# A change to a kernel

A Trainium2 kernel in raw Bass. Each change is traced through the code before it is run; then its result is given, and at the end why.

## The inputs

From the reference program:

~~~python
D_MODEL = 1024
BATCH = 1
SEQ = 512
DEPTH = 1
FOURIER_GROUPS = 4
FOURIER_WIDTH = D_MODEL // 2
FOURIER_GROUP_DIM = FOURIER_WIDTH // FOURIER_GROUPS
MLA_HEADS = 8
QK_NOPE_DIM = 64
QK_ROPE_DIM = 32
V_HEAD_DIM = (D_MODEL // 2) // MLA_HEADS
Q_LORA_RANK = 384
KV_LORA_RANK = 256
Q_BLOCK = 128
ROPE_THETA = 10000.0
D_FF = 2816
NORM_EPS = 1e-6
N_ADA = 9
W_IN_COLS = FOURIER_WIDTH + Q_LORA_RANK + KV_LORA_RANK + QK_ROPE_DIM + 2 * D_MODEL
SPLIT_1 = FOURIER_WIDTH
SPLIT_2 = SPLIT_1 + Q_LORA_RANK
SPLIT_3 = SPLIT_2 + KV_LORA_RANK
SPLIT_4 = SPLIT_3 + QK_ROPE_DIM
HEAD_DIM = 64
NSA_HEADS = 8
NSA_KV = 2
DSA_HEADS = 8
IDX_HEADS = 4
IDX_DIM = 64
CMP_LEN = 32
CMP_STRIDE = 16
CMP_HIDDEN = 2 * HEAD_DIM
SLC_LEN = 64
SLC_TOPN = 16
WIN = 512
DSA_TOPK = 256
D_FF_2 = 4 * D_MODEL
D_MIX = (NSA_HEADS + DSA_HEADS) * HEAD_DIM
EPS = 1e-6
SLC_Q_BLOCK = 16
NEG = -1e30
NSA_COLS = [NSA_HEADS * HEAD_DIM] + [NSA_KV * HEAD_DIM] * 6 + [NSA_HEADS * 3]
D_IN = sum(IN_COLS)
def setup_inputs(seed=0):
    out = dict(first_inputs(seed))
    for name, value in second_inputs(seed + 1).items():
        if name != "x":
            out[name + "_2"] = value
    return out
def setup_inputs(seed=0):
    import zlib
    import numpy as np
    out = dict(_drawn_inputs(seed))
    spreads = {}
    factors = {'ada_b': 4.127,
     'ffn1_norm': 8.0,
     'mix_norm': 8.0,
     'q_norm': 8.0,
     'w_q_up': 8.0,
     'kv_norm': 8.0,
     'w_kv_up': 4.817,
     'w_mla_out': 4.517,
     'ffn2_norm': 8.0,
     'b_ada_2': 3.469,
     'g_pre_mix_2': 4.467,
     'g_post_mix_2': 8.0,
     'g_pre_ffn_2': 8.0,
     'g_post_ffn_2': 8.0,
     'cmp_pe_k_2': 8.0,
     'cmp_pe_v_2': 56.514,
     'cmp_w1_k_2': 3.105,
     'cmp_w2_k_2': 3.165}
    for name, (base, spread) in spreads.items():
        noise = np.random.default_rng([zlib.crc32(name.encode()), seed]).standard_normal(out[name].shape)
        drawn = base * np.exp(spread * noise) if base else spread * noise
        out[name] = __import__('jax').numpy.asarray(drawn.astype(out[name].dtype))
    for name, factor in factors.items():
        out[name] = (out[name] * factor).astype(out[name].dtype)
    return out
~~~

## The kernel

This version passes the check below. Parts that the changes do not touch are left out, as marked.

~~~python
from contextlib import ExitStack
import numpy as np
import concourse.bass as bass
from concourse import mybir
F32 = mybir.dt.float32
F32R = mybir.dt.float32r
I32 = mybir.dt.int32
ALU = mybir.AluOpType
ACT = mybir.ActivationFunctionType
AX = mybir.AxisListType.X
P = 128
D = 1024
T = 512
NC = D // P
NQ = T // P
# ... lines 16 to 28 left out
START = 3
SLOT = 2048
# ... lines 31 to 44 left out
W_QUP = W_FO + 2
W_KVUP = W_QUP + 2
W_GATE = W_KVUP + 1
W_MLA = W_GATE + 8
W_OUT = W_MLA + 2
W_FFN2 = W_OUT + 4
W_IN2 = W_FFN2 + FFN_TILES
W_CMP = W_IN2 + 11
W_OUT2 = W_CMP + 4
W_FFN3 = W_OUT2 + 4
N_TILES = W_FFN3 + 32
# ... lines 56 to 62 stand in the diff
V_ADA2, V_PREMIX, V_POSTMIX, V_PREFFN, V_POSTFFN = 128, 176, 184, 192, 200
V_PE = 256
A_FFN1, A_MIX, A_FFN2, A_PREMIX, A_POSTMIX, A_PREFFN, A_POSTFFN, A_G1, A_G3 = range(0, 72, 8)
X_INIT, X_F1A, X_F1B, X_MIX, X_F2A, X_F2B, X_FINAL, X_ATT, X_END = range(0, 72, 8)
def constants():
    k = np.zeros((P, K_COLS), np.float32)
    k[:, K_ID:K_ID + P] = np.eye(P)
    for d0 in range(0, P, 64):
        for m in range(32):
            k[d0 + m + 32, K_R64 + d0 + m] = -1
            k[d0 + m, K_R64 + d0 + m + 32] = 1
# ... lines 74 to 93 left out
def build(nc, a, out, debug=None):
# ... lines 95 to 97 left out
    def place(name, shape, dt=F32, at=None):
        n = 4 * int(np.prod(shape[1:]))
        if at is None:
# ... lines 101 to 103 left out
    def sem(name):
        return ctx.enter_context(nc.semaphore(name))
    raw = place("raw", [P, 2, SLOT])
    w_hi = place("w_hi", [P, 2, SLOT], F32R)
    w_lo = place("w_lo", [P, 2, SLOT], F32R)
    xT = place("xT", [P, NC, T])
    h_hi = place("h_hi", [P, NC, T], F32R)
    h_lo = place("h_lo", [P, NC, T], F32R)
    kst = place("kst", [P, K_COLS])
    ones = place("ones", [P, P])
    vec = place("vec", [P, 320])
    mod = place("mod", [P, 120])
    fac = place("fac", [P, 72])
    cT = place("cT", [P, 2, NC])
# ... lines 118 to 130 left out
    x_nat = place("x_nat", [P, NQ, D], at=at(0))
# ... lines 132 to 136 left out
    ada = place("ada", [P, 2, NC, 256], at=at(68))
    ada_sum = place("ada_sum", [P, 2, 256], at=at(84))
# ... lines 139 to 185 left out
    vc = place("vc", [P, T + CMP_STRIDE], at=at(78.25))
    qi = place("qi", [P, 2, T], at=at(80.5))
    ki = place("ki", [P, T], at=at(84.5))
    relu = place("relu", [P, 2, T], at=at(86.5))
    small2 = place("small2", [P, 64], at=at(90.5))
    y2 = place("y2", [P, NC, T], at=at(64))
    small1 = place("small1", [P, 64], at=at(90))
    sg3 = place("sg3", [P, 4, T], at=at(80))
    o_nat = place("o_nat", [P, NQ, D], at=at(0))
    pos1 = place("pos1", [P, T], I32, at=at(44))
# ... lines 196 to 206 stand in the diff
    ada_summed, ada_mm, mod_read, fac_ready = sem("ada_summed"), sem("ada_mm"), sem("mod_read"), sem("fac_ready")
    dve_step, act_step, pool_step = sem("dve_step"), sem("act_step"), sem("pool_step")
    x_ready, y_ready = sem("x_ready"), sem("y_ready")
    n_sq, n_acc, n_sum, n_std, n_rb = (sem(f"norm_{s}") for s in ("sq", "acc", "sum", "std", "rb"))
    l_sq, l_acc, l_sum, l_std, l_rb = (sem(f"lat_{s}") for s in ("sq", "acc", "sum", "std", "rb"))
    h_t, h_hi_done, h_lo_done = sem("h_t"), sem("h_hi_done"), sem("h_lo_done")
    l_t, l_hi_done, l_lo_done = sem("l_t"), sem("l_hi_done"), sem("l_lo_done")
    ffn = [{s: sem(f"ffn{i}_{s}") for s in ("silu", "hid")} for i in (1, 2)]
    f3 = {s: sem(f"ffn3_{s}") for s in ("relu", "sq", "hid")}
    win_mm, win_hi, win_free = sem("win_mm"), sem("win_hi"), sem("win_free")
    ang, tab_ready, sin_done = sem("ang"), sem("tab_ready"), sem("sin_done")
    rp_mm, rp_raw, rp_rot, rp_out = sem("rp_mm"), sem("rp_raw"), sem("rp_rot"), sem("rp_out")
    kv_mm, kv_ev, kr_copied = sem("kv_mm"), sem("kv_ev"), sem("kr_copied")
    at_s, at_nm, at_exp, at_tr, at_ev, at_pv, at_o, at_sum, at_pt = (sem(f"at_{s}") for s in ("s", "nm", "exp", "tr", "ev", "pv", "o", "sum", "pt"))
    o_hi_done, o_lo_done = sem("o_hi_done"), sem("o_lo_done")
    gate_mm, gate_done, yb_mm, yb_read, yb_sum, yb_hi, yb_lo = (
        sem(s) for s in ("gate_mm", "gate_done", "yb_mm", "yb_read", "yb_sum", "yb_hi", "yb_lo"))
    wo_mm = sem("wo_mm")
    nat_mm, nat_sig, nat_ev = sem("nat_mm"), sem("nat_sig"), sem("nat_ev")
    ix_mm, ix_relu, ix_acc, score_ready = sem("ix_mm"), sem("ix_relu"), sem("ix_acc"), sem("score_ready")
    vc_ev, blk_t, blk_hi_done, blk_lo_done = sem("vc_ev"), sem("blk_t"), sem("blk_hi_done"), sem("blk_lo_done")
    cm_o, cm_o_ev = sem("cmp_o"), sem("cmp_o_ev")
    cm_hid, cm_hid_ev, blk_clear = sem("cm_hid"), sem("cm_hid_ev"), sem("blk_clear")
    cm_gelu, cm_kv, cm_kv_ev = sem("cm_gelu"), sem("cm_kv"), sem("cm_kv_ev")
    cm_s, cm_sub, cm_exp, cm_p, cm_tr, cm_ev = (sem(f"cmp_{s}") for s in ("s", "sub", "exp", "p", "tr", "ev"))
    out_tr, out_ev, out_done = sem("out_tr"), sem("out_ev"), sem("out_done")
    wo2_mm = sem("wo2_mm")
    ident = kst[:, K_ID:K_ID + P]
# ... lines 235 to 237 left out
    def tile_plan():
# ... lines 239 to 242 left out
        for j, (c0, n) in enumerate(((IN_Q, 256), (IN_Q + 256, 256), (IN_KV + P, P + ROPE_1), (0, 256), (256, 256))):
# ... lines 244 to 256 left out
        def parts(*names):
            loads, c = [], 0
            for name, n in names:
                first = I2[name] if isinstance(name, str) else I2[name[0]] + name[1]
# ... lines 261 to 270 left out
        for j, name in enumerate(("ks", "kw")):
# ... lines 272 to 274 left out
        for j, name in enumerate(("cmp_w1_k_2", "cmp_w1_v_2")):
# ... lines 276 to 286 left out
    def slot(t, n, kc, cols):
        return t[:, n % 2, 0:kc * cols].rearrange("p (k c) -> p k c", c=cols)
    def ffn_tiles(i):
        w = (W_FFN1, W_FFN2)[i]
        gate_w, up_w, down_w = (w2d(a[f"ffn{i + 1}_w_{s}"]) for s in ("gate", "up", "down"))
        halves, it0 = [], 0
        for iters in ITERS:
            halves.append((w, it0, iters))
            w += 2 * iters + 8
            it0 += iters
        return halves, gate_w, up_w, down_w
    def signal(ins, s, i, per, tiles=1):
        ins.then_inc(tile_used, tiles) if i % per == per - 1 else ins.then_inc(s, 1)
    def wait_product(eng, s, i, per, n0, tiles=1, before=0):
        if i % per == per - 1:
            eng.wait_ge(tile_used, n0 + (i // per + 1) * tiles)
        else:
            eng.wait_ge(s, before + i // per * (per - 1) + i % per + 1)
    ROT2 = [(W_IN2 + j, c) for j in (0, 1, 4, 5) for c in (0, 1)] + [(W_IN2 + 6, 0)]
    ROT2 += [(W_IN2 + j, c) for j in (7, 8, 9, 10) for c in (0, 1)]
    def wait_rot2(eng, i):
        if ROT2[i][1]:
            eng.wait_ge(tile_used, ROT2[i][0] + 1)
        else:
# ... lines 311 to 319 stand in the diff
        def load_ada(s):
            w, c = ada_rows(s)
            if s >= 2:
                sp.wait_ge(ada_summed, s - 1)
            sp.dma_start(ada[:, s % 2], w[:, :, c:c + 256]).then_inc(ada_in[s % 2], 16)
        def load_tile(n):
            loads, kc, cols = plan[n]
            sp.wait_ge(split_done, n - 1)
            for src, c0, m, p0 in loads:
                sp.dma_start(slot(raw, n, kc, cols)[p0:p0 + src.shape[0], :, c0:c0 + m], src).then_inc(raw_in[n % 2], 16)
        def load_gu(n0, i, w, it0, u, first=False):
            if not first:
                sp.wait_ge(split_done, n0 + 2 * i + u - 1)
            src = w[:, :, bass.ds((i + it0) * 256, 256)]
            sp.dma_start(slot(raw, n0 + u, NC, 256), src).then_inc(raw_in[(n0 + u) % 2], 16)
        def load_down(n0, w, k0, kc, j, u):
            n = n0 + 2 * j + u
            sp.wait_ge(split_done, n - 1)
            sp.dma_start(slot(raw, n, kc, 256), w[:, k0 + u * kc:k0 + u * kc + kc, 256 * j:256 * j + 256]).then_inc(raw_in[n % 2], 16)
        for i in range(2):
            halves, gate_w, up_w, down_w = ffn_tiles(i)
            for half, (n0, it0, iters) in enumerate(halves):
# ... lines 342 to 351 stand in the diff
                with sp.Fori(i0, iters) as it:
                    for u, w in enumerate((gate_w, up_w)):
                        load_gu(n0, it, w, it0, u)
                    for u in range(2):
                        s = s0 + u
                        w, c = ada_rows(s)
                        sp.wait_ge(ada_summed, it * 2 + (s - 1))
                        sp.dma_start(ada[:, s % 2], w[:, :, bass.ds(it * 512 + c, 256)]).then_inc(ada_in[s % 2], 16)
                kc = iters
                for j in range(4):
                    for u in range(2):
                        load_down(n0 + 2 * iters, down_w, 2 * it0, kc, j, u)
                    if i == 0 and j % 2 == 0:
                        for u in range(2):
                            load_ada(s0 + 2 * iters + j + u)
# ... lines 367 to 369 left out
            else:
                for n in range(W_IN2, W_FFN3):
                    load_tile(n)
                    if n == W_CMP:
                        for j, name in enumerate(("cmp_w2_k_2", "cmp_w2_k_2", "cmp_w2_v_2")):
                            sp.wait_ge(split_done, n)
                            sp.dma_start(w2sb[:, j, :], a[name].rearrange("o p d -> p (o d)")).then_inc(w2_in, 16)
        up_w, down_w = w2d(a["w_up_2"]), w2d(a["w_down_2"])
        for half in range(2):
            n0 = W_FFN3 + 16 * half
            with sp.Fori(0, 4) as it:
                for u in range(2):
                    sp.wait_ge(split_done, it * 2 + (n0 + u - 1))
                    src = up_w[:, :, bass.ds(it * 512 + (2048 * half + 256 * u), 256)]
                    sp.dma_start(slot(raw, n0 + u, NC, 256), src).then_inc(raw_in[(n0 + u) % 2], 16)
# ... lines 385 to 387 left out
        for m in range(NC):
            sp.wait_ge(out_ev, m + 1)
            sp.dma_start(out.rearrange("o (c p) d -> p (o c) d", p=P)[:, :, P * m:P * m + P],
                         o_nat[:, :, P * m:P * m + P]).then_inc(out_done, 16)
        sp.wait_ge(out_done, 16 * NC)
    @block.gpsimd
    def _(pool):
        def split(n, kc, cols, i=0, per=0, first=False, rows=P):
# ... lines 396 to 398 left out
            if not first:
                pool.wait_ge(tile_used, i * per + (n - 1))
            pool.tensor_tensor(hi[:, 0:8], src[:, 0:8], ones[:, 0:8], ALU.mult)
            hi_rest, src_rest = hi[:, 8:size], src[:, 8:size]
            pool.tensor_scalar(hi_rest, src_rest, 1.0, 1.0, ALU.mult, ALU.mult).then_inc(hi_done, 1)
            pool.wait_ge(hi_done, i * per + (n + 1))
            pool.tensor_tensor(lo, src, hi.bitcast(F32), ALU.subtract).then_inc(split_done, 1)
# ... lines 406 to 421 left out
        for half in range(2):
# ... lines 423 to 472 left out
    def _(pe):
        def mm3(o, wh, wl, xh, xl, start, stop):
            pe.matmul(o, wh, xh, start=start, stop=False)
            pe.matmul(o, wh, xl, start=False, stop=False)
            return pe.matmul(o, wl, xh, start=False, stop=stop)
        def group(o, n, kc, cols, c0, m, xh, xl, k0=0, start=True, stop=True):
            wh, wl = slot(w_hi, n, kc, cols), slot(w_lo, n, kc, cols)
            for k in range(kc):
                last = mm3(o, wh[:, k, c0:c0 + m], wl[:, k, c0:c0 + m], xh[:, k0 + k], xl[:, k0 + k],
                           start and k == 0, stop and k == kc - 1)
            return last
        def pair_of_groups(banks, n, h_ready, first_done=None):
            wh, wl = slot(w_hi, n, NC, 256), slot(w_lo, n, NC, 256)
            for k in range(NC):
                pe.wait_ge(h_lo_done, h_ready + k + 1)
                for m in range(2):
                    c = slice(P * m, P * m + P)
                    last = mm3(ps[:, banks[m]], wh[:, k, c], wl[:, k, c], h_hi[:, k], h_lo[:, k], k == 0, k == NC - 1)
                    if first_done is not None and k == NC - 1 and m == 0:
                        last.then_inc(first_done, 1)
            return last
        def norm_sum(i):
            pe.wait_ge(n_acc, 8 * i + 8)
            if i:
                pe.wait_ge(n_std, i)
            pe.matmul(ps[:, B_NORM], ones[:], sq_sum[:], start=True, stop=True).then_inc(n_sum, 1)
        def ada_mm_step(s, i=0, per=0, col=None):
            pe.wait_ge(ada_summed, i * per + (s + 1))
            for half in range(2):
                c = 2 * s + half
# ... lines 503 to 511 stand in the diff
                last = pe.transpose(ps[:, m % 4, P * c:P * c + P], x_nat[:, c, P * m:P * m + P], ident)
            last.then_inc(x_tr, 1)
        pe.wait_ge(vec_in, 16 * N_VEC)
        pe.transpose(ps[:, B_NORM2, 0:109], vnat[0:109, 0, :], ident[0:109, 0:109])
        pe.transpose(ps[:, B_NORM2, 128:208], vnat[0:80, 1, :], ident[0:80, 0:80])
        for j in range(2):
# ... lines 518 to 545 stand in the diff
                        pe.wait_ge(x_ready, jj * 4 + (x0 + 2 * jo - 2))
                        for u in range(2):
                            n = n1 + 2 * jo + u
                            pe.wait_ge(split_done, jj * 4 + (n + 1))
                            pe.wait_ge(f["hid"], 2 * it0 + iters * (u + 1) + START)
                            for m in range(2):
                                last = group(ps[:, 2 * jo + m], n, iters, 256, P * m, P, g_hi, g_lo,
                                             k0=iters * u, start=u == 0, stop=u == 1)
                            last.then_inc(tile_used, 1)
                    if i == 0:
                        for u in range(2):
                            ada_mm_step(s0 + 2 * iters + u, jj, 2)
        run_ffn(0)
        norm_sum(1)
# ... lines 560 to 564 left out
        for j, outs in enumerate((((0, P), (P, P)), ((0, P), (P, P)), ((0, P), (64, QK)), ((0, P), (P, P)), ((0, P), (P, P)))):
            n = W_MIX + j
            pe.wait_ge(split_done, n + 1)
            if j == 0:
                signal(pair_of_groups((0, 1), n, 8, win_mm), win_mm, 1, 2)
                g = 2
                continue
            for c0, m in outs:
                last = win_group(g, n, NC, plan[n][2], c0, m, h_hi, h_lo)
                signal(last, win_mm, g, 2)
                g += 1
        for i, (b, s) in enumerate(((B_NORM, sq_sum), (B_NORM2, sq_sum2))):
            pe.wait_ge(l_acc, (3, 5)[i])
            pe.matmul(ps[:, b], ones[:], s[:], start=True, stop=True).then_inc(l_sum, 1)
        n = W_DFT_D
        pe.wait_ge(split_done, n + 1)
        ch, cl = slot(w_hi, n, 1, 256)[:, 0], slot(w_lo, n, 1, 256)[:, 0]
# ... lines 582 to 592 left out
        for j in range(2):
            pe.wait_ge(split_done, W_DFT_S + j + 1)
# ... lines 595 to 603 left out
        for j in range(2):
            n = W_FO + j
            pe.wait_ge(split_done, n + 1)
# ... lines 607 to 618 left out
        for r in range(10):
            if 1 <= r <= 8:
                h = r - 1
                if h % 4 == 0:
                    pe.wait_ge(split_done, W_QUP + h // 4 + 1)
# ... lines 624 to 629 left out
        pe.wait_ge(split_done, n + 1)
# ... lines 631 to 644 left out
        def attention(att):
# ... lines 646 to 674 left out
            def turn_pair(u):
                pair = finished_pair(att, u)
# ... lines 677 to 683 left out
                if pair:
                    pe.wait_ge(o_lo_done, att["c0"] + pair)
# ... lines 686 to 702 left out
        for i in range(16):
            n = W_GATE + i // 2
            if i % 2 == 0:
                pe.wait_ge(split_done, n + 1)
# ... lines 707 to 711 left out
        for i in range(8):
            n = W_MLA + i // 4
            if i % 4 == 0:
                pe.wait_ge(split_done, n + 1)
# ... lines 716 to 718 left out
        for i in range(8):
            n = W_OUT + i // 2
            if i % 2 == 0:
                pe.wait_ge(split_done, n + 1)
            pe.wait_ge(yb_read, 5 + i) if i < 4 else pe.wait_ge(x_ready, X_MIX + i - 3)
# ... lines 724 to 742 left out
        def next_tile(n):
            pe.wait_ge(split_done, n + 1)
# ... lines 745 to 784 left out
        group(ps[:, 6], n, NC, 256, P, P, h_hi, h_lo).then_inc(tile_used, 1)
# ... lines 786 to 790 left out
        for j in range(2):
            pe.wait_ge(blk_lo_done, j + 1)
            pe.wait_ge(vc_ev, 1)
            for u in range(2):
                n = W_CMP + 2 * j + u
                next_tile(n)
                wh, wl = slot(w_hi, n, 16, P), slot(w_lo, n, 16, P)
# ... lines 798 to 801 left out
                last.then_inc(tile_used, 1)
# ... lines 803 to 805 left out
        pe.wait_ge(w2_in, 48)
# ... lines 807 to 841 left out
        for i in range(8):
# ... lines 843 to 847 left out
            signal(group(ps[:, i % 4], n, NC, 256, P * (i % 2), P, h_hi, h_lo), wo2_mm, i, 2)
        norm_sum(5)
        norm_sum(6)
        for half in range(2):
            n0 = W_FFN3 + 16 * half
            with pe.Fori(0, 4) as it:
                for u in range(2):
                    pe.wait_ge(split_done, it * 2 + (n0 + u + 1))
                    pe.wait_ge(f3["relu"], it * 4 + (16 * half - 2 + 2 * u + START))
                    if half:
                        pe.wait_ge(y_ready, 14 + 2 * u)
                    pair_of_groups((2 * u, 2 * u + 1), n0 + u, 32).then_inc(tile_used, 1)
            pe.wait_ge(f3["relu"], 16 * half + 16 + START)
            n1 = n0 + 8
            with pe.Fori(0, 2) as jj:
                for jo in range(2):
                    pe.wait_ge(y_ready, jj * 4 + (8 * half + 8 + 2 * jo - 2))
                    for u in range(2):
                        n = n1 + 2 * jo + u
                        pe.wait_ge(split_done, jj * 4 + (n + 1))
                        pe.wait_ge(f3["hid"], 16 * half + 8 * (u + 1) + START)
# ... lines 869 to 871 left out
                        last.then_inc(tile_used, 1)
        norm_sum(7)
        for m in range(NC):
            pe.wait_ge(x_ready, X_END + m + 1)
# ... lines 876 to 878 left out
                last = pe.transpose(ps[:, m % 4, P * c:P * c + P], xT[:, m, P * c:P * c + P], ident)
            last.then_inc(out_tr, 1)
    def norm_squares(act, i, ready, first, src):
        for m in range(NC):
            act.wait_ge(ready, first + m + 1)
            if 8 * i + m >= 2:
                act.wait_ge(n_acc, 8 * i + m - 1)
            act.activation(sq[:, m % 2], src[:, m], ACT.Square).then_inc(n_sq, 1)
    def norm_root(act, i):
        act.wait_ge(n_sum, i + 1)
# ... lines 889 to 896 stand in the diff
    def _(act):
        def step(ins):
            steps[0] += 1
            ins.then_inc(act_step, 1)
            act.wait_ge(act_step, steps[0])
        steps = [0]
        def rows(v, lo, n, r, c=0):
            src = v.rearrange("o (m p) -> (o m) p", p=P) if len(v.shape) == 2 else v.rearrange("(m p) -> m p", p=P)
            act.dma_start(vnat[r:r + n, c, :], src[lo:lo + n]).then_inc(vec_in, 16)
        for j, name in enumerate(("c", "c_2")):
            act.dma_start(cT[:, j, :], a[name].rearrange("o (p j) -> p (o j)", j=NC)).then_inc(vec_in, 16)
        for name, n, r in (("ffn1_norm", 8, V_FFN1), ("mix_norm", 8, V_MIX), ("ffn2_norm", 8, V_FFN2),
                           ("final_norm", 8, V_FINAL), ("q_norm", 3, V_QN), ("kv_norm", 2, V_KVN), ("ada_b", 72, V_ADA1)):
            rows(a[name], 0, n, r)
        for name, n, r in (("b_ada_2", 48, V_ADA2), ("g_pre_mix_2", 8, V_PREMIX), ("g_post_mix_2", 8, V_POSTMIX),
                           ("g_pre_ffn_2", 8, V_PREFFN), ("g_post_ffn_2", 8, V_POSTFFN)):
            rows(a[name], 0, n, r - P, 1)
        for j, name in enumerate(("cmp_pe_k_2", "cmp_pe_v_2")):
            for u in range(2):
                act.dma_start(pe_nat[:, j, HD * u:HD * u + HD], a[name].rearrange("o l d -> (o l) d")).then_inc(vec_in, 16)
        act.wait_ge(vec_in, 16 * N_VEC)
# ... lines 918 to 925 stand in the diff
                with act.Fori(0, iters) as it:
                    for m in range(2):
                        act.wait_ge(tile_used, it * 2 + (n0 + 1))
                        act.wait_ge(f["hid"], it * 2 + (2 * it0 + START))
                        act.activation(sg[:, m], ps[:, m], ACT.Silu).then_inc(f["silu"], 1)
            norm_squares(act, (1, 3)[i], x_ready, (X_F1B, X_F2B)[i], xT)
        run_ffn(0)
        norm_root(act, 1)
        mod_high(act, 1, 24)
        for j in range(5):
# ... lines 936 to 938 left out
        for j in range(4):
            wait_product(act, win_mm, 6 + j, 2, W_MIX)
            act.copy(u_hi[:, j], ps[:, (6 + j) % 4]).then_inc(win_hi, 1)
        for j in range(8):
            g = 10 + j
            wait_product(act, win_mm, j, 8, W_DFT_D, before=5)
            act.copy(a_hi[:, 2 * (j % 2):2 * (j % 2) + 2, j // 2, :],
                     ps[:, g % 4].rearrange("p (c m) -> p c m", c=2)).then_inc(win_hi, 1)
        for i, (b, dst, n) in enumerate(((B_NORM, std, Q_RANK), (B_NORM2, rb, KV_RANK))):
            act.wait_ge(l_sum, i + 1)
            act.wait_ge(h_lo_done, 16)
            act.activation(dst[:], ps[:, b], ACT.Sqrt, scale=1.0 / n, bias=eps[:, 0:1]).then_inc(l_std, 1)
        for j in range(5):
            act.wait_ge(l_t, j + 1)
            act.copy(ln_hi[:, j], tt[:, j % 2]).then_inc(l_hi_done, 1)
        for j in range(4):
            g = 18 + j
            wait_product(act, win_mm, j, 4, W_DFT_S, tiles=2, before=12)
            act.copy(u_hi[:, j], ps[:, g % 4]).then_inc(win_hi, 1)
# ... lines 958 to 964 left out
        act.dma_start(pos1[:], a["positions"].broadcast_to([P, T])).then_inc(pos_in, 16)
        sines(tab1, 0)
        for r in range(9):
            if r >= 2:
                act.wait_ge(rp_out, r - 1)
            if r == 0:
                act.wait_ge(win_free, 30)
                act.copy(rp_raw1[0:QK, 0], kr_raw[:]).then_inc(rp_raw, 1)
            else:
                wait_product(act, rp_mm, r - 1, 4, W_QUP)
                act.copy(rp_raw1[0:QK, r % 2], ps[0:QK, r % 2]).then_inc(rp_raw, 1)
        for i in range(MLA_HEADS + NQ):
            wait_product(act, kv_mm, i, MLA_HEADS + NQ, W_KVUP)
            if i < MLA_HEADS:
                act.copy(k_all[0:NOPE, i], ps[0:NOPE, 5 + i % 3]).then_inc(kv_ev, 1)
            else:
                act.copy(v_all[:, i - MLA_HEADS], ps[:, 5 + i % 3]).then_inc(kv_ev, 1)
        def attention(att, oh, first_chunk):
# ... lines 983 to 995 left out
            def turn(t):
# ... lines 997 to 1001 left out
                act.copy(pt[:, t % 2, 0:w], ps[:, B_T[t % 2], 0:w]).then_inc(at_ev, 1)
            def out_high(u):
                pair = finished_pair(att, u)
                if pair is not None:
                    act.wait_ge(at_pt, att["c0"] + pair + 1)
                    act.copy(oh[:, pair], ps[:, B_PAIR]).then_inc(o_hi_done, 1)
# ... lines 1008 to 1019 left out
        for i in range(8):
            act.wait_ge(yb_sum, i + 1)
            act.copy(h_hi[:, i], tt[:, i % 2]).then_inc(yb_hi, 1)
# ... lines 1023 to 1030 left out
        act.dma_start(pos2[:], a["positions_2"].broadcast_to([P, T])).then_inc(pos_in, 16)
        sines(tab2, 1)
        def raw_copy(i):
            wait_rot2(act, i)
            act.wait_ge(rp_out, 9 + i - 1)
            act.copy(rp_raw2[:, (9 + i) % 2], ps[:, (9 + i) % 2]).then_inc(rp_raw, 1)
        for i in range(4):
            raw_copy(i)
        for c in range(NQ):
            wait_product(act, nat_mm, c, NQ, W_IN2 + 2, tiles=2)
# ... lines 1041 to 1049 left out
        act.wait_ge(tile_used, W_IN2 + 7)
        act.copy(vc[:, 0:T], ps[:, 6]).then_inc(vc_ev, 1)
        for i in range(9, 17):
            raw_copy(i)
            if i in (12, 16):
# ... lines 1055 to 1057 left out
                if j:
                    act.wait_ge(tile_used, W_CMP + 2)
# ... lines 1060 to 1063 left out
        for j in range(2):
            act.wait_ge(tile_used, W_CMP + 2 * j + 2)
# ... lines 1066 to 1073 left out
        for qc in range(NQ):
            act.wait_ge(cm_o, qc + 1)
            act.copy(o_nat2[:, qc, 0:NSA_HEADS * HD], ps[:, 1 + qc % 2]).then_inc(cm_o_ev, 1)
# ... lines 1077 to 1082 left out
        for half in range(2):
            n0 = W_FFN3 + 16 * half
            with act.Fori(0, 4) as it:
                for j in range(4):
                    u, m = j // 2, j % 2
                    act.wait_ge(tile_used, it * 2 + (n0 + u + 1))
                    act.wait_ge(f3["sq"], it * 4 + (16 * half + START))
                    act.activation(sg3[:, j], ps[:, j], ACT.Relu).then_inc(f3["relu"], 1)
        norm_squares(act, 7, y_ready, 16, y2)
        norm_root(act, 7)
    @block.vector
    def _(dve):
        count = [0]
        def step(ins):
            count[0] = count[0] + 1
            ins.then_inc(dve_step, 1)
            dve.wait_ge(dve_step, count[0])
# ... lines 1100 to 1103 left out
        dve.memset(ones[:], 1.0).then_inc(set_up, 1)
        for k, s in enumerate([f[name] for f in ffn for name in ("silu", "hid")] + [f3[name] for name in ("relu", "sq", "hid")]):
            dve.memset(free[:, k:k + 1], 0.0).then_inc(s, START)
        def norm_add(i, m):
# ... lines 1108 to 1113 left out
            else:
                dve.wait_ge(n_acc, 8 * i + m)
                dve.tensor_tensor(sq_sum[:], sq_sum[:], sq[:, m % 2], ALU.add).then_inc(n_acc, 1)
        def norm_inverse(i):
            dve.wait_ge(n_std, i + 1)
            dve.reciprocal(rb[:], std[:]).then_inc(n_rb, 1)
            dve.wait_ge(n_rb, i + 1)
        def chunks_then_add(i, chunk):
            for m in range(NC + 1):
                if m < NC:
# ... lines 1124 to 1138 stand in the diff
                                             ALU.add, ALU.subtract).then_inc(h_lo_done, 1)
        def ada_step(s, i=0, per=0):
            b = s % 2
            c = 0 if s < ADA_1 else 1
            dve.wait_ge(ada_in[b], i * (8 * per) + 16 * (s // 2 + 1))
            if s >= 2:
                dve.wait_ge(ada_mm, i * per + (s - 1))
            step(dve.tensor_scalar(ada_sum[:, b], ada[:, b, 0], cT[:, c, 0:1], None, ALU.mult))
            for j in range(1, NC):
                ins = dve.scalar_tensor_tensor(ada_sum[:, b], ada[:, b, j], cT[:, c, j:j + 1], ada_sum[:, b],
                                               ALU.mult, ALU.add)
                if j < NC - 1:
                    step(ins)
            ins.then_inc(ada_summed, 1)
        def copy_x(m):
            dve.wait_ge(x_tr, m + 1)
            dve.tensor_copy(xT[:, m], ps[:, m % 4]).then_inc(x_ready, 1)
        chunks_then_add(0, copy_x)
# ... lines 1157 to 1167 stand in the diff
            reads[0] += 1
            dve.wait_ge(mod_read, reads[0])
        reads = [0]
# ... lines 1171 to 1179 stand in the diff
        def run_ffn(i):
            f = ffn[i]
            for half, (n0, it0, iters) in enumerate(ffn_tiles(i)[0]):
                s0 = (ADA_START, ADA_START + 16, 38, 50)[2 * i + half]
                start = count[0]
                per = 14 + 4
                with dve.Fori(0, iters) as it:
                    count[0] = it * per + start
                    for u in range(2):
                        ada_step(s0 + u, it, 2)
                    for m in range(2):
                        dve.wait_ge(f["silu"], it * 2 + (2 * it0 + m + 1 + START))
                        dve.wait_ge(tile_used, it * 2 + (n0 + 2))
                        k = 2 * it + m
                        dve.wait_ge(f["hid"], it * 2 + (2 * it0 + m + START))
                        step(dve.tensor_tensor(tt[:, m], sg[:, m], ps[:, 2 + m], ALU.mult))
                        step(dve.tensor_copy(g_hi[:, bass.ds(k, 1)], tt[:, m:m + 1]))
                        dve.tensor_tensor(g_lo[:, bass.ds(k, 1)], tt[:, m:m + 1], g_hi[:, bass.ds(k, 1)].bitcast(F32),
                                          ALU.subtract).then_inc(f["hid"], 1)
                count[0] = start + per * iters
                if i == 0 and half == 0:
                    read_mod(16, 40, V_ADA1 + 16, ADA_START + 12)
                    step(dve.tensor_scalar(fac[:, A_G1:A_G1 + 8], mod[:, 16:24], 0.5, None, ALU.mult))
                x0 = ((X_F1A, X_F1B), (X_F2A, X_F2B))[i][half]
                n1 = n0 + 2 * iters
                def down(m):
                    if i == 0 and m % 4 == 0:
                        for u in range(2):
                            ada_step(s0 + 2 * iters + m // 2 + u)
                    dve.wait_ge(tile_used, n1 + 2 * (m // 2) + 2)
                    add_product(m % 4, m, (A_G1, A_G3)[i])
                if half == 0:
                    for m in range(NC):
                        down(m)
                    dve.wait_ge(x_ready, x0 + 8)
# ... lines 1215 to 1217 left out
        read_mod(40, 72, V_ADA1 + 40, ADA_STEPS_1)
        read_mod(72, 2 * ADA_STEPS_1, V_ADA2, ADA_STEPS_1)
# ... lines 1220 to 1229 left out
        for j in range(5):
# ... lines 1231 to 1235 left out
            else:
                dve.wait_ge(l_acc, j)
                dve.tensor_tensor(s[:], s[:], sq[:, j % 2], ALU.add).then_inc(l_acc, 1)
# ... lines 1239 to 1251 left out
        for j in range(6):
            if j < 5:
                if j >= 2:
                    dve.wait_ge(l_lo_done, j - 1)
                dve.scalar_tensor_tensor(tt[:, j % 2], lat[:, j], column(vec, V_QN + j), (std if j < 3 else rb)[:],
                                         ALU.mult, ALU.mult).then_inc(l_t, 1)
# ... lines 1258 to 1268 left out
        def angles(b, pos, tab):
            freq = column(kst, K_FREQ + b)
            dve.wait_ge(pos_in, 16 * (b + 1))
# ... lines 1272 to 1281 left out
            dve.tensor_scalar(tt[:, 0], tt[:, 0], 1.0, None, ALU.mult).then_inc(ang, 1)
            dve.wait_ge(ang, 2 * b + 1)
            dve.scalar_tensor_tensor(tt[:, 1], tt[:, 0], -1.0, tt[:, 0], ALU.mult, ALU.max).then_inc(ang, 1)
# ... lines 1285 to 1290 left out
        def rotate(r, rows, src, tab, dst):
# ... lines 1292 to 1296 left out
            dve.tensor_tensor(dst, tt[0:rows, 0], tt[0:rows, 1], ALU.add).then_inc(rp_out, 1)
# ... lines 1298 to 1303 left out
        def attention(att, oh, ol, between=None):
            units, t0, u0, p, small = (att[k] for k in ("units", "t0", "u0", "p", "small"))
            steps = 4 * len(units)
            def maxima(t):
# ... lines 1308 to 1319 left out
                dve.tensor_scalar(small[:, 8 + t % 8:9 + t % 8], mx, -x["scale"], None, ALU.mult).then_inc(at_nm, 1)
            def normalised(u):
# ... lines 1322 to 1330 left out
                if not x["added"]:
                    dve.tensor_tensor(dst, src, rs_all, ALU.mult).then_inc(at_o, 1)
                else:
# ... lines 1334 to 1336 left out
                    dve.tensor_tensor(new, src, rs_all, ALU.mult).then_inc(at_o, 1)
                    dve.wait_ge(at_o, u0 + u + 1)
                    dve.tensor_tensor(dst, dst, new, ALU.add).then_inc(at_sum, 1)
            def out_low(u):
                pair = finished_pair(att, u)
                if pair is not None:
                    dve.wait_ge(o_hi_done, att["c0"] + pair + 1)
# ... lines 1344 to 1360 left out
        for m in range(NC + 1):
            if m < NC:
                wait_product(dve, yb_mm, m, 4, W_MLA)
                dve.wait_ge(gate_done, 16)
                dve.tensor_tensor(gate[:, m], ps[:, m % 4], gate[:, 8 + m], ALU.mult).then_inc(yb_read, 1)
# ... lines 1366 to 1368 left out
                dve.tensor_tensor(tt[:, m % 2], gate[:, m], ya[:, m], ALU.add).then_inc(yb_sum, 1)
            if m >= 1:
# ... lines 1371 to 1373 left out
                dve.tensor_tensor(h_lo[:, k], tt[:, k % 2], h_hi[:, k].bitcast(F32), ALU.subtract).then_inc(yb_lo, 1)
        def mix_out(m):
            wait_product(dve, wo_mm, m, 2, W_OUT)
            dve.scalar_tensor_tensor(xT[:, m], ps[:, m % 4], column(mod, 40 + m), xT[:, m],
                                     ALU.mult, ALU.add).then_inc(x_ready, 1)
# ... lines 1379 to 1388 left out
        def final_norm(m):
            dve.scalar_tensor_tensor(xT[:, m], xT[:, m], column(vec, V_FINAL + m), rb[:],
                                     ALU.mult, ALU.mult).then_inc(x_ready, 1)
# ... lines 1392 to 1497 left out
        def cmp_scores(qc):
# ... lines 1499 to 1502 left out
            for odd in range(2):
                mask = kst[:, K_CADD + 32 * qc:K_CADD + 32 * qc + 32].unsqueeze(1).broadcast_to([P, 4, 32])
                ins = dve.tensor_tensor(s[:, odd:8:2], heads(ps[:, 5 - qc % 2 + 2 * odd, 0:128]), mask, ALU.add)
# ... lines 1506 to 1541 left out
        for half in range(2):
# ... lines 1543 to 1595 left out
~~~

## The check

Each version is built for the chip and then run in the instruction-level simulator with its race detector on. The run must end, and the outputs must be finite and agree with the reference within bounds. A version can fail by a data race, a semaphore race, a deadlock, NaN or inf, wrong values, a read of memory that it has not written, or a refusal by the build. The simulator fills memory that was never written with NaN and refuses most reads of bytes that still belong to an earlier tile. The race detector takes semaphore waits and drains, with what follows from them, as order. Queue order serves between TensorE's matmuls and transposes, except in the row-tile case below; on another engine it does not order a compute instruction's write after an earlier compute instruction's read, whatever the distance. It also counts as data races, when nothing orders them, two engines on one PSUM bank and 32-partition quadrant, reads included; two matmuls from different row tiles of one tiling mode into one bank and quadrant; and two Pool instructions in which different Q7 cores both read or both write the same 16 partitions, the cores being counted from each operand's start partition. A wait on an engine's compute instruction covers its earlier compute instructions. Most reads of SBUF or PSUM bytes last written under another tensor's name are refused, padding included.

## Change 1, to the kernel above

~~~diff
--- before.py
+++ after.py
@@ -56,7 +56,8 @@
 ADA_1 = 9 * D // 256
 ADA_STEPS = ADA_1 + 6 * D // 256
 ADA_STEPS_1 = 38
-ADA_START = 8
+START_STEPS = (0, 4, 1, 5, 2, 6, 3, 7)
+ADA_START = len(START_STEPS)
 K_ID, K_R64, K_R96, K_CAUSAL, K_CADD, K_CMUL, K_FREQ = 0, 128, 256, 352, 864, 992, 1120
 K_COLS = 1122
 V_FFN1, V_MIX, V_FFN2, V_FINAL, V_QN, V_KVN, V_ADA1 = 0, 8, 16, 24, 32, 35, 37
@@ -196,11 +197,13 @@
     pos2 = place("pos2", [P, T], I32, at=at(86.5))
     ps = ctx.enter_context(nc.psum_tensor("ps", [P, 8, 512], F32))
     B_ADA, B_NORM, B_NORM2 = 4, 5, 6
+    id_in, row_ready = sem("id_in"), sem("row_ready")
     raw_in = [sem("raw_in0"), sem("raw_in1")]
     hi_done = sem("hi_done")
     split_done = sem("split_done")
     tile_used = sem("tile_used")
-    x_in, kst_in, vec_in, pos_in, w2_in = sem("x_in"), sem("kst_in"), sem("vec_in"), sem("pos_in"), sem("w2_in")
+    x_in = [sem(f"x_in{j}") for j in range(4)]
+    kst_in, vec_in, pos_in, w2_in = sem("kst_in"), sem("vec_in"), sem("pos_in"), sem("w2_in")
     set_up = sem("set_up")
     x_tr, vec_tr, vec_ready, c_ready = sem("x_tr"), sem("vec_tr"), sem("vec_ready"), sem("c_ready")
     ada_in = [sem("ada_in0"), sem("ada_in1")]
@@ -311,9 +314,11 @@
             eng.wait_ge(rp_mm, 6 + sum(1 - last for _, last in ROT2[:i + 1]))
     @block.sync
     def _(sp):
-        sp.dma_start(kst[:], a["kst"]).then_inc(kst_in, 16)
+        sp.dma_start(kst[:, 0:P], a["kst"][:, 0:P]).then_inc(id_in, 16)
         x_rows = a["x"].rearrange("o (c p) d -> p (o c) d", p=P)
-        sp.dma_start(x_nat[:], x_rows).then_inc(x_in, 16)
+        for j in range(4):
+            c = slice(2 * P * j, 2 * P * j + 2 * P)
+            sp.dma_start(x_nat[:, :, c], x_rows[:, :, c]).then_inc(x_in[j], 16)
         def ada_rows(s):
             w, c = (a["ada_w"], 256 * s) if s < ADA_1 else (a["w_ada_2"], 256 * (s - ADA_1))
             return w.rearrange("o (p j) n -> p (o j) n", j=NC), c
@@ -342,10 +347,14 @@
                 i0 = 0
                 s0 = (ADA_START, ADA_START + 16, 38, 50)[2 * i + half]
                 if n0 == 0:
-                    for s in range(ADA_START):
-                        load_ada(s)
-                        if s in (1, 4):
-                            load_gu(0, 0, (gate_w, up_w)[s == 4], 0, int(s == 4), first=True)
+                    for q, s in enumerate(START_STEPS):
+                        w, c = ada_rows(s)
+                        if q >= 2:
+                            sp.wait_ge(ada_summed, q - 1)
+                        sp.dma_start(ada[:, q % 2], w[:, :, c:c + 256]).then_inc(ada_in[q % 2], 16)
+                        if q in (1, 5):
+                            load_gu(0, 0, (gate_w, up_w)[q == 5], 0, int(q == 5), first=True)
+                    sp.dma_start(kst[:, P:K_COLS], a["kst"][:, P:K_COLS]).then_inc(kst_in, 16)
                     load_ada(s0)
                     load_ada(s0 + 1)
                     i0 = 1
@@ -503,9 +512,10 @@
                 o = ps[:, B_ADA, c:c + 1] if per == 0 else ps[:, B_ADA, bass.ds(i * (2 * per) + c, 1)]
                 last = pe.matmul(o, ada_sum[:, s % 2, P * half:P * half + P], ones[:, 0:1], start=True, stop=True)
             last.then_inc(ada_mm, 1)
-        pe.wait_ge(kst_in, 16)
-        pe.wait_ge(x_in, 16)
+        pe.wait_ge(id_in, 16)
         for m in range(NC):
+            if m % 2 == 0:
+                pe.wait_ge(x_in[m // 2], 16)
             if m >= 4:
                 pe.wait_ge(x_ready, X_INIT + m - 3)
             for c in range(NQ):
@@ -518,28 +528,72 @@
             last = pe.transpose(ps[:, B_NORM2, V_PE + 32 * j:V_PE + 32 * j + 32], pe_nat[:, j, :], ident[0:32, 0:32])
         last.then_inc(vec_tr, 1)
         pe.wait_ge(set_up, 1)
-        norm_sum(0)
-        for s in range(ADA_START):
-            ada_mm_step(s)
+        def start_row(q):
+            if q == 0:
+                pe.wait_ge(c_ready, 1)
+                pe.wait_ge(vec_ready, 1)
+            if q >= 2:
+                pe.wait_ge(row_ready, q - 1)
+            pe.wait_ge(ada_in[q % 2], 16 * (q // 2 + 1))
+            for j in range(NC):
+                last = pe.matmul(ps[0:1, 6 + q % 2, 0:256], cT[:, 0, j:j + 1], ada[:, q % 2, j], start=j == 0, stop=j == NC - 1)
+            last.then_inc(ada_summed, 1)
+        def start_columns(q):
+            pe.wait_ge(row_ready, q + 1)
+            if q >= 2:
+                pe.wait_ge(mod_read, q // 2)
+            for half in range(2):
+                c = 2 * START_STEPS[q] + half
+                last = pe.matmul(ps[:, B_ADA, c:c + 1], ada_sum[0:1, q % 2, P * half:P * half + P], ones[0:1, 0:1],
+                                 start=True, stop=True)
+            last.then_inc(ada_mm, 1)
+        def first_gates(pair):
+            wh, wl = slot(w_hi, 0, NC, 256), slot(w_lo, 0, NC, 256)
+            pe.wait_ge(split_done, 1)
+            for k in (2 * pair, 2 * pair + 1):
+                pe.wait_ge(h_lo_done, k + 1)
+                for m in range(2):
+                    c = slice(P * m, P * m + P)
+                    last = mm3(ps[:, m], wh[:, k, c], wl[:, k, c], h_hi[:, k], h_lo[:, k], k == 0, k == NC - 1)
+            return last
+        for pair in range(4):
+            for q in (2 * pair, 2 * pair + 1):
+                start_row(q)
+            if pair == 0:
+                norm_sum(0)
+            for q in (2 * pair, 2 * pair + 1):
+                start_columns(q)
+            if pair:
+                first_gates(pair - 1)
+        first_gates(3).then_inc(tile_used, 1)
+        def gate_up(i, half, it, tiles=(0, 1)):
+            f = ffn[i]
+            n0, it0, iters = ffn_tiles(i)[0][half]
+            x0 = ((X_F1A, X_F1B), (X_F2A, X_F2B))[i][half]
+            s0 = (ADA_START, ADA_START + 16, 38, 50)[2 * i + half]
+            for u in tiles:
+                pe.wait_ge(split_done, it * 2 + (n0 + u + 1))
+                pe.wait_ge((f["silu"], f["hid"])[u], it * 2 + (2 * it0 + START))
+                if half:
+                    pe.wait_ge(x_ready, x0 - 2 + 2 * u)
+                pair_of_groups((2 * u, 2 * u + 1), n0 + u, (0, 16)[i]).then_inc(tile_used, 1)
+            for u in range(2):
+                ada_mm_step(s0 + u, it, 2)
         def run_ffn(i):
             f = ffn[i]
             halves = ffn_tiles(i)[0]
             for half, (n0, it0, iters) in enumerate(halves):
                 s0 = (ADA_START, ADA_START + 16, 38, 50)[2 * i + half]
                 x0 = ((X_F1A, X_F1B), (X_F2A, X_F2B))[i][half]
-                pe.wait_ge(mod_read, (1, 2, 4, 4)[2 * i + half])
-                with pe.Fori(0, iters) as it:
-                    for u in range(2):
-                        pe.wait_ge(split_done, it * 2 + (n0 + u + 1))
-                        pe.wait_ge((f["silu"], f["hid"])[u], it * 2 + (2 * it0 + START))
-                        if half:
-                            pe.wait_ge(x_ready, x0 - 2 + 2 * u)
-                        pair_of_groups((2 * u, 2 * u + 1), n0 + u, (0, 16)[i]).then_inc(tile_used, 1)
-                    for u in range(2):
-                        ada_mm_step(s0 + u, it, 2)
+                pe.wait_ge(mod_read, (4, 5, 7, 7)[2 * i + half])
+                first = i == 0 and half == 0
+                if first:
+                    gate_up(0, 0, 0, tiles=(1,))
+                with pe.Fori(int(first), iters) as it:
+                    gate_up(i, half, it)
                 pe.wait_ge(f["silu"], 2 * (it0 + iters) + START)
                 if i == 0:
-                    pe.wait_ge(mod_read, 2)
+                    pe.wait_ge(mod_read, 5)
                 n1 = n0 + 2 * iters
                 with pe.Fori(0, 2) as jj:
                     for jo in range(2):
@@ -889,8 +943,8 @@
         if i:
             act.wait_ge(n_rb, i)
         act.activation(std[:], ps[:, B_NORM], ACT.Sqrt, scale=1.0 / D, bias=eps[:, 0:1]).then_inc(n_std, 1)
-    def mod_high(act, i, shift):
-        for m in range(NC):
+    def mod_high(act, i, shift, chunks=range(NC)):
+        for m in chunks:
             act.wait_ge(h_t, 8 * i + m + 1)
             act.activation(h_hi[:, m], tt[:, m % 2], ACT.Identity, bias=mod[:, shift + m:shift + m + 1]).then_inc(h_hi_done, 1)
     @block.scalar
@@ -918,8 +972,15 @@
         act.activation(cT[:, 0, :], cT[:, 0, :], ACT.Silu).then_inc(c_ready, 1)
         act.wait_ge(set_up, 1)
         norm_squares(act, 0, x_ready, X_INIT, xT)
-        norm_root(act, 0)
-        mod_high(act, 0, 0)
+        for pair in range(4):
+            for q in (2 * pair, 2 * pair + 1):
+                act.wait_ge(ada_summed, q + 1)
+                if q >= 2:
+                    act.wait_ge(ada_mm, q - 1)
+                act.copy(ada_sum[0:1, q % 2, :], ps[0:1, 6 + q % 2, 0:256]).then_inc(row_ready, 1)
+            if pair == 0:
+                norm_root(act, 0)
+            mod_high(act, 0, 0, chunks=(2 * pair, 2 * pair + 1))
         def run_ffn(i):
             f = ffn[i]
             for half, (n0, it0, iters) in enumerate(ffn_tiles(i)[0]):
@@ -1124,15 +1185,15 @@
                     chunk(m)
                 if m >= 1:
                     norm_add(i, m - 1)
-        def modulated(i, factor, shift):
-            for m in range(NC + 1):
-                if m < NC:
+        def modulated(i, factor, shift, chunks=range(NC)):
+            for m in [*chunks, None]:
+                if m is not None:
                     if m >= 2:
                         dve.wait_ge(h_lo_done, 8 * i + m - 1)
                     dve.scalar_tensor_tensor(tt[:, m % 2], xT[:, m], column(fac, factor + m), rb[:],
                                              ALU.mult, ALU.mult).then_inc(h_t, 1)
-                if m >= 1:
-                    k = m - 1
+                if m != chunks[0]:
+                    k = chunks[-1] if m is None else m - 1
                     dve.wait_ge(h_hi_done, 8 * i + k + 1)
                     dve.wait_ge(h_t, 8 * i + k + 1)
                     dve.scalar_tensor_tensor(h_lo[:, k], tt[:, k % 2], column(mod, shift + k), h_hi[:, k].bitcast(F32),
@@ -1157,11 +1218,9 @@
         dve.wait_ge(vec_tr, 1)
         for lo, hi in ((0, 109), (128, 208), (256, 320)):
             ins = dve.tensor_copy(vec[:, lo:hi], ps[:, B_NORM2, lo:hi])
-        step(ins)
+        ins.then_inc(vec_ready, 1)
+        dve.wait_ge(vec_ready, 1)
         norm_inverse(0)
-        dve.wait_ge(c_ready, 1)
-        for s in range(ADA_START):
-            ada_step(s)
         def read_mod(lo, hi, bias, steps_done):
             dve.wait_ge(ada_mm, steps_done)
             dve.tensor_tensor(mod[:, lo:hi], ps[:, B_ADA, lo:hi], vec[:, bias:bias + hi - lo], ALU.add).then_inc(mod_read, 1)
@@ -1171,9 +1230,17 @@
         def gained(dst, scale_at, gain):
             step(dve.scalar_tensor_tensor(fac[:, dst:dst + 8], mod[:, scale_at:scale_at + 8], 1.0, vec[:, gain:gain + 8],
                                           ALU.add, ALU.mult))
-        read_mod(0, 16, V_ADA1, ADA_START)
-        gained(A_FFN1, 8, V_FFN1)
-        modulated(0, A_FFN1, 0)
+        for pair in range(4):
+            c = slice(2 * pair, 2 * pair + 2)
+            dve.wait_ge(ada_mm, 2 * pair + 2)
+            m2, p2v, v2v = (t.rearrange("p (a b) -> p a b", a=2)[:, :, c]
+                            for t in (mod[:, 0:16], ps[:, B_ADA, 0:16], vec[:, V_ADA1:V_ADA1 + 16]))
+            dve.tensor_tensor(m2, p2v, v2v, ALU.add).then_inc(mod_read, 1)
+            reads[0] += 1
+            dve.wait_ge(mod_read, reads[0])
+            step(dve.scalar_tensor_tensor(fac[:, A_FFN1 + c.start:A_FFN1 + c.stop], mod[:, 8 + c.start:8 + c.stop], 1.0,
+                                          vec[:, V_FFN1 + c.start:V_FFN1 + c.stop], ALU.add, ALU.mult))
+            modulated(0, A_FFN1, 0, chunks=(c.start, c.start + 1))
         def add_product(bank, m, factor):
             dve.scalar_tensor_tensor(xT[:, m], ps[:, bank], column(fac, factor + m), xT[:, m],
                                      ALU.mult, ALU.add).then_inc(x_ready, 1)
~~~

### Trace

1. Hunks in order.
- Constants: `START_STEPS` is a permutation of 0..7; `ADA_START` stays 8.
- Semaphores: adds `id_in` and `row_ready`; `x_in` becomes four.
- SP start: `kst` columns 0..127 signal `id_in`; x arrives in four column pieces.
- SP ada loads: order follows `START_STEPS`; the up tile goes after q=5; `kst[:, P:K_COLS]` is loaded after the loop on `kst_in`.
- PE start: waits `id_in` and `x_in[m // 2]`; the `kst_in` wait is removed.
- PE first steps: `start_row` (banks 6, 7), `start_columns` (bank 4), `first_gates` (banks 0, 1), `gate_up`; `mod_read` targets change.
- ACT: copies rows into `ada_sum[0:1]`, interleaved with `norm_root` and `mod_high` by chunk pairs.
- DVE: `modulated` takes chunks; `vec_ready` replaces a step; eight `ada_step` calls go; modulation is read in four pairs.

2. x pieces: piece j holds columns 256j..256j+255. PE takes m=0,1 after `x_in[0]` and m=6,7 after `x_in[3]`. The transposes need only `ident`, `kst` columns 0..127, which `id_in` covers.

3. Can row products overwrite the vector transposes in bank 6? DVE copies bank 6 out, then increments `vec_ready`; `start_row(0)` has `pe.wait_ge(vec_ready, 1)`. `c_ready` covers `cT`. Row q=2 returns to bank 6 after `row_ready` 1, ACT's copy of q=0; q=7 returns to bank 7 after `row_ready` 6, the copy of q=5. The banks are protected.

4. Operands: `cT[:, 0, j:j+1]` against `ada[:, q%2, j]` gives [1, 256] on partition 0. `start_columns` contracts one partition, `ada_sum[0:1, ...]` with 128 columns against `ones[0:1, 0:1]`, giving [128, 1]. Both outputs fit one bank. Row zero is the only row-tile start, and ACT writes fp32 to SBUF, so these shapes are legal.

5. `ada_sum` reuse: ACT at q=2 waits `ada_mm` 1, so PE has consumed q=0; q=7 waits 6. PE reads after `row_ready` q+1. The later DVE write for s=8 follows DVE's wait for `ada_mm` 8. `ada_summed` gets 8 increments from PE, and DVE's ninth comes after that same wait, so the two producers are ordered.

6. `ada` loads: q=2 waits `ada_summed` 1, q=7 waits 6, and `load_ada(8)` waits 7. For s=8, `ada_in[0]` must be 16·5=80: q=0,2,4,6 plus s=8 supply exactly that.

7. Does bank 4 collide with DVE reads? Pair 0 writes columns 0,1,8,9 (steps 0 and 4), and DVE reads them after `ada_mm` 2. PE's q=2 waits `mod_read` 1; q=6 waits 3. Step 8 comes after `pe.wait_ge(mod_read, 4)`. No PE write coincides with a read. Later targets 5, 7, 7 equal the former 2, 4, 4 plus three additional reads.

8. Cycle test. PE does rows 0 and 1, then `norm_sum(0)`, then columns. ACT copies both rows before `norm_root`, while DVE's `norm_inverse` waits for that root and then for `ada_mm` 2. DVE then raises `h_t`, ACT raises `h_hi_done`, and DVE raises `h_lo_done` 1,2. PE's pair 1 rows need `row_ready` 1,2 and their `ada` loads, which SP issues after `ada_summed` 1,2; its columns need row 3, which ACT reaches after chunks 0,1; `first_gates(0)` then has h chunks 0,1. The last call takes chunks 6,7. The gate tile is loaded after q=1, before any wait that depends on it. No cycle forms.

9. Chunked `modulated`: chunks (0,1) give m = 0, 1, None with k = 0 then 1. Chunks (2,3) start with `h_lo_done` 1 before reusing `tt[:, 0]`, then 2 before `tt[:, 1]`. The final pair finishes k=7. Its `mod` and `fac` columns have been written behind `mod_read` and `step` waits.

10. First tile: `first_gates` starts banks 0 and 1 at k=0, stops at k=7 and increments `tile_used` to 1. The x copies out of those banks precede `h_lo_done` on DVE. `gate_up(0, 0, 0, tiles=(1,))` brings it to 2, and the PE loop starts at 1. ACT and DVE loops still start at 0 and find targets 1 and 2. The removed DVE steps lower `count` consistently.

11. The removed wait: `pe.wait_ge(kst_in, 16)` formerly covered the whole of `kst`, and DVE inherited that order through `x_tr`. Now `id_in` covers only columns below 128. The remainder increments `kst_in`, yet no added or printed line waits for `kst_in`. Do printed readers use the remainder? `freq = column(kst, K_FREQ + b)` uses columns from 1120, and `mask = kst[:, K_CADD + 32 * qc:...]` uses columns from 864. `angles` has `pos_in`, a different DMA from ACT.

12. Could a later SP transfer supply the order? `load_ada(8)` is issued afterwards and DVE waits on its `ada_in[0]`. The Trainium skill's DMA page says completion is not FIFO per issuing engine, and that a dependent access needs the full semaphore of the DMA concerned. So queue order alone does not close it. Some `kst` users, including most of `angles`, are left out; a `kst_in` wait there is not visible, and the change adds none.

13. Weighing: the new PSUM and `ada_sum` traffic is closed by `vec_ready`, `row_ready`, `ada_mm` and `mod_read`. The open place is the deferred `kst` remainder, whose only printed completion wait was deleted. The data will probably land long before use, so values would likely be right, but the write and its later reads stay unordered. A data race is forecast, with doubt only because some users are unprinted.

Verdict before the run: it fails with a data race (chance of passing: 32 in 100).

### Result

The version passed the check.

## Why change 1 passed

A near version failed with a semaphore race:

~~~text
SemaphoreRace: PE (I-1318) waits for semaphore $107 x_in >= 16, which can be met by SP (I-137) (incremented it to 16) and also by SP (I-140) (incremented it to 64): on hardware the wait may pass after either.
~~~

From that version to this one:

~~~diff
--- before.py
+++ after.py
@@ -203,5 +203,6 @@
     split_done = sem("split_done")
     tile_used = sem("tile_used")
-    x_in, kst_in, vec_in, pos_in, w2_in = sem("x_in"), sem("kst_in"), sem("vec_in"), sem("pos_in"), sem("w2_in")
+    x_in = [sem(f"x_in{j}") for j in range(4)]
+    kst_in, vec_in, pos_in, w2_in = sem("kst_in"), sem("vec_in"), sem("pos_in"), sem("w2_in")
     set_up = sem("set_up")
     x_tr, vec_tr, vec_ready, c_ready = sem("x_tr"), sem("vec_tr"), sem("vec_ready"), sem("c_ready")
@@ -318,5 +319,5 @@
         for j in range(4):
             c = slice(2 * P * j, 2 * P * j + 2 * P)
-            sp.dma_start(x_nat[:, :, c], x_rows[:, :, c]).then_inc(x_in, 16)
+            sp.dma_start(x_nat[:, :, c], x_rows[:, :, c]).then_inc(x_in[j], 16)
         def ada_rows(s):
             w, c = (a["ada_w"], 256 * s) if s < ADA_1 else (a["w_ada_2"], 256 * (s - ADA_1))
@@ -515,5 +516,5 @@
         for m in range(NC):
             if m % 2 == 0:
-                pe.wait_ge(x_in, 16 * (m // 2 + 1))
+                pe.wait_ge(x_in[m // 2], 16)
             if m >= 4:
                 pe.wait_ge(x_ready, X_INIT + m - 3)
~~~

The easiest place to break is the x load, which is now four DMAs in flight at once. PE must know that its own piece has landed before `pe.transpose` reads `x_nat`. `x_in = [sem(f"x_in{j}") for j in range(4)]`, with one `.then_inc(x_in[j], 16)` and `pe.wait_ge(x_in[m // 2], 16)`, gives each wait a single DMA whose increments can meet it.

The near version kept one `x_in` with thresholds 16, 32, 48 and 64. Its message says `x_in >= 16` can be met by I-137 (to 16) and also by I-140 (to 64); these are likely the first and the fourth piece. The rule comes from the message, and the DMA page of the Trainium skill agrees: the engines of one DMA finish independently, so DMAs in flight that share a semaphore can fill one another's count before any one has fully landed. The lines that differ are the semaphore declaration, the increment and the wait.

The other new traffic is closed by `row_ready`, `ada_mm`, `mod_read` and `vec_ready`, as the trace's steps 3, 5 and 7 recount correctly. With the race detector on, the pass also shows that the late `kst[:, P:K_COLS]` is ordered with its readers in this build; likely DVE's printed wait on `ada_in[0]` for `load_ada(8)` does it: SP issues that load behind the remainder, both cover 128 partitions and so use all 16 engines, and by the DMA page each engine's increment lands only after its earlier writes.

On a chip. No chip run of this version is shown, and a pass in the simulator leaves that open.

The trace in hindsight. Step 13 went wrong. Step 11 says of the remainder that "no added or printed line waits for `kst_in`", which is true of the print, and step 13 turned it into "stay unordered". Yet the change still declares `kst_in` and attaches it to exactly the columns from `P` on, while PE's early reads moved to `id_in`. The printed transposes behind the deleted PE wait read only `ident` of `kst`. The readers that step 11 names, `freq` and `mask`, lost the only printed wait for `kst_in`, but that does not show that they lost their only order; that DVE had no other order than the one through `x_tr` was assumed. Step 12 is right that queue order alone does not close it, but an open place is not a found race.

Step 2 reached the x pieces and matched `m` to `x_in`, but did not ask why there are four semaphores. The four DMAs issued with no wait between them showed the risk, and one increment per semaphore closed it.

The counts in steps 5 to 10 hold. The forecast race is absent: the version passed.

To carry over. When one load is split into several DMAs in flight, check that each partial wait has a semaphore that only its own piece increments, or that every other increment of it is ordered after the wait or after the increments that the wait counts. When a wait moves to a narrower piece, check whether all the lines that could hold the reader's other wait are printed before forecasting a race.
